# Two-layer trunk: stick-breaking attention, then gated short convolution, with RMS norms

A Trainium2 kernel in raw Bass, and a series of changes to it. Each change is traced through the code, then its result is given.

Five engine programs run side by side and are ordered only by semaphores. Weights arrive in `raw`; ScalarE rounds each piece into a `wh` slot, VectorE puts the remainder into `wl`, and TensorE forms three products per tile in PSUM, with `hi_done`, `lo_done` and `piece_used` counting sixteen pieces per iteration. Layer 0 loops over sixteen heads, projecting head h while the softplus sums, weights and gate of head h - 1 are finished in buffers carved out of `stage0` and `stage1`. Layer 1 loops over sixteen channel tiles with a three-tap convolution and a gate. For each layer the squares of its input are summed into `acc`, from which the inverse root mean square is spread into `rs_b`.

## The inputs

The reference program's inputs, by name, type and shape:

~~~text
x: float32 [1, 512, 2048]
positions: int32 [1, 512]
norm_g: float32 [2, 2048]
sb_w_in: float32 [1, 2048, 8192]
sb_w_out: float32 [1, 2048, 2048]
sc_w_in: float32 [1, 2048, 8192]
sc_conv_w: float32 [1, 3, 2048]
sc_conv_b: float32 [1, 2048]
sc_w_out: float32 [1, 2048, 2048]
mla_w_in: float32 [0, 2048, 2880]
mla_q_norm: float32 [0, 512]
mla_w_uq: float32 [0, 512, 3072]
mla_kv_norm: float32 [0, 256]
mla_w_ukv: float32 [0, 256, 4096]
mla_qn_nope: float32 [0, 128]
mla_qn_rope: float32 [0, 64]
mla_kn_nope: float32 [0, 128]
mla_kn_rope: float32 [0, 64]
mla_w_out: float32 [0, 2048, 2048]
ret_w_in: float32 [0, 2048, 12288]
ret_out_norm: float32 [0, 4096]
ret_w_out: float32 [0, 4096, 2048]
~~~

## The kernel

This version passes the check below.

~~~python
from contextlib import ExitStack
import numpy as np
import concourse.bass as bass
import concourse.mybir as mybir
from concourse.alu_op_type import AluOpType as ALU
ACT = mybir.ActivationFunctionType
F32 = mybir.dt.float32
F32R = mybir.dt.float32r
P = 128
SEQ = 512
D = 2048
KT = D // P
TB = SEQ // P
EPS = 1e-6
MASKED = -1e30
QSCALE = float(P) ** -0.5
PIECE = 512
PIECES = 16
STEPS = KT // 4
WSLOTS = 4
RAWSLOTS = 2
IN0 = 0
OUT0 = IN0 + KT * PIECES
IN1 = OUT0 + STEPS * PIECES
OUT1 = IN1 + KT * PIECES
Z_AT = {3: 0, 2: 512, 0: 896, 1: 1024}
Z_COLS = 1280
AT_PSUM = [0, 512, 1024, 1280]
AT_SBUF = [0, 512, 896, 1152]
AT_FROM = [0, 128, 256, 256]
AT_COLS = 1408
BANKS = [0, 1, 6, 7]
BANK_Z = 2
BANK_O = 5
BANK_RS = 5
G_AT, CW_AT, CB_AT, PARAMS = 0, 2 * KT, 5 * KT, 6 * KT
def wait(engine, semaphore, value):
    if isinstance(value, int) and value <= 0:
        return
    engine.wait_ge(semaphore, value)
def trunk(nc, x_t, params, sb_w_in, sb_w_out, sc_w_in, sc_w_out, x1_t, out_t):
    x_v, x1_v, out_v = (a.rearrange("(k p) t -> p k t", p=P) for a in (x_t, x1_t, out_t))
    w_in = [w[0].rearrange("(k p) n -> p k n", p=P) for w in (sb_w_in, sc_w_in)]
    w_out = [w[0].rearrange("(k p) n -> p k n", p=P) for w in (sb_w_out, sc_w_out)]
    with ExitStack() as ctx:
        def sb(name, shape, dt=F32):
            return ctx.enter_context(nc.sbuf_tensor(name, shape, dt))
        def sem(name):
            return ctx.enter_context(nc.semaphore(name))
        xh = sb("x_high", [P, KT, SEQ], F32R)
        xl = sb("x_low", [P, KT, SEQ], F32R)
        yh = sb("y_high", [P, KT, SEQ], F32R)
        yl = sb("y_low", [P, KT, SEQ], F32R)
        raw = sb("w_raw", [P, RAWSLOTS, 2 * PIECE])
        wh = sb("w_high", [P, WSLOTS, PIECE], F32R)
        wl = sb("w_low", [P, WSLOTS, PIECE], F32R)
        stage0 = sb("stage0", [P, 2 * Z_COLS])
        stage1 = sb("stage1", [P, 4 * SEQ])
        qh, ql, kh, kl, vh, vl = (sb(n, [P, SEQ], F32R) for n in ("q_high", "q_low", "k_high", "k_low", "v_high", "v_low"))
        ah = sb("a_high", [P, AT_COLS], F32R)
        al = sb("a_low", [P, AT_COLS], F32R)
        ident = sb("ident", [P, P])
        ones = sb("ones", [P, P])
        mask = sb("mask", [P, 3, P])
        rs_b = sb("rs_b", [P, SEQ])
        rs2_b = sb("rs2_b", [P, SEQ])
        diag = sb("diag", [P, SEQ])
        sq = sb("sq", [P, 2, SEQ])
        prm = sb("prm", [P, PARAMS])
        rsn = sb("rsn", [P, 5, TB])
        ps = ctx.enter_context(nc.psum_tensor("ps", [P, 8, 512], F32))
        acc = rs2_b
        stage = [stage0[:, 0:1024], stage0[:, 1024:2048], stage1[:, 0:1024], stage1[:, 1024:2048]]
        ta = stage0[:, 0:Z_COLS]
        tb_ = stage0[:, Z_COLS:2 * Z_COLS]
        f = stage1[:, 0:SEQ]
        fv = stage1[:, SEQ:2 * SEQ]
        gs = stage1[:, 2 * SEQ:3 * SEQ]
        ge = stage1[:, 3 * SEQ:4 * SEQ]
        cu = stage0[:, 0:SEQ + 2]
        t1 = stage0[:, SEQ + 2:2 * SEQ + 2]
        cv = stage0[:, 2 * SEQ + 2:3 * SEQ + 2]
        bb = stage0[:, 3 * SEQ + 2:4 * SEQ + 2]
        res = [fv, stage0[:, Z_COLS:Z_COLS + SEQ], stage0[:, Z_COLS + SEQ:Z_COLS + 2 * SEQ], stage0[:, 0:SEQ]]
        z = ps[:, BANK_Z:BANK_Z + 3, :].rearrange("p b n -> p (b n)")
        landed = [sem(f"landed{i}") for i in range(RAWSLOTS)]
        hi_done, lo_done, piece_used = sem("hi_done"), sem("lo_done"), sem("piece_used")
        params_landed, zeroed, consts = sem("params_landed"), sem("zeroed"), sem("consts")
        x_landed = [sem(f"x_landed{i}") for i in range(4)]
        r_landed = [sem(f"r_landed{i}") for i in range(4)]
        stored = [sem(f"stored{i}") for i in range(4)]
        x_hi, x_lo = sem("x_hi"), sem("x_lo")
        squared, summed, cleared = sem("squared"), sem("summed"), sem("cleared")
        ssq_done, rs_steps, rs_root, rs_sum = sem("ssq_done"), sem("rs_steps"), sem("rs_root"), sem("rs_sum")
        proj_read = sem("proj_read")
        qk_hi, qk_lo = sem("qk_hi"), sem("qk_lo")
        v_t, v_hi, v_lo = sem("v_t"), sem("v_hi"), sem("v_lo")
        z_done, z_masked, softplus, logits = sem("z_done"), sem("z_masked"), sem("softplus"), sem("logits")
        a_done, a_t, a_hi, a_lo = sem("a_done"), sem("a_t"), sem("a_hi"), sem("a_lo")
        gate_act, gate_steps, conv_steps = sem("gate_act"), sem("gate_steps"), sem("conv_steps")
        av_done, y_read, y_hi, y_lo = sem("av_done"), sem("y_read"), sem("y_hi"), sem("y_lo")
        x1_ready = sem("x1_ready")
        block = ctx.enter_context(nc.Block())
        def raw_piece(slot, out):
            load = raw[:, slot // 2 % RAWSLOTS, :]
            if out:
                return load.rearrange("p (k n) -> p k n", k=4)[:, :, P * (slot % 2):P * (slot % 2 + 1)]
            return load[:, PIECE * (slot % 2):PIECE * (slot % 2 + 1)].rearrange("p (k n) -> p k n", k=4)
        def split_piece(w, slot):
            return w[:, slot % WSLOTS, :].rearrange("p (k n) -> p k n", k=4)
        RS_STEPS = 8
        @block.sync
        def _(sp):
            def load(n0, part, src):
                wait(sp, lo_done, n0 + 2 * part - 2)
                sp.dma_start(raw[:, part % RAWSLOTS, :].rearrange("p (k n) -> p k n", n=src.shape[-1]), src)\
                  .then_inc(landed[part % RAWSLOTS], 16)
            def in_loads(layer, n0, tile, parts=range(8)):
                for part in parts:
                    col = (part // 2) * D + tile * P
                    load(n0, part, w_in[layer][:, 8 * (part % 2):8 * (part % 2) + 8, bass.ds(col, P)])
            def x_load(i):
                wait(sp, squared, 2 * i - 6)
                wait(sp, x_lo, 2 * i - 6)
                sp.dma_start(stage[i % 4].rearrange("p (k n) -> p k n", k=2), x_v[:, 2 * i:2 * i + 2, :]).then_inc(x_landed[i % 4], 16)
            def residual_load(layer, tile):
                if tile >= 4:
                    sp.wait_ge(stored[tile % 4], 16 * (STEPS * layer + tile // 4))
                    if layer == 0:
                        sp.wait_ge(x_lo, KT + tile - 3)
                        sp.wait_ge(squared, KT + tile - 3)
                elif layer == 0:
                    sp.wait_ge((v_t, a_done, a_done, a_t)[tile], KT)
                else:
                    sp.wait_ge(stored[tile], 16 * STEPS)
                    sp.wait_ge(y_lo, 2 * KT)
                sp.dma_start(res[tile % 4], (x_v, x1_v)[layer][:, tile, :]).then_inc(r_landed[tile % 4], 16)
            def store(layer, tile):
                sp.wait_ge(x1_ready, KT * layer + tile + 1)
                sp.dma_start((x1_v, out_v)[layer][:, tile, :], res[tile % 4]).then_inc(stored[tile % 4], 16)
            def beside(layer, part):
                step, part = divmod(part, 8)
                for i in range(4):
                    if step and part == 2 + i // 2:
                        store(layer, 4 * step - 4 + i)
                    if step < STEPS and part == 5:
                        residual_load(layer, 4 * step + i)
            def out_phase(layer, n0):
                for part in range(8 * STEPS):
                    kt, col = 4 * (part % 8 // 2), 4 * P * (part // 8) + 2 * P * (part % 2)
                    load(n0 + PIECES * (part // 8), part % 8, w_out[layer][:, kt:kt + 4, col:col + 2 * P])
                    beside(layer, part)
            sp.dma_start(prm[:, :], params).then_inc(params_landed, 16)
            x_load(0)
            in_loads(0, IN0, 0, [0])
            for i in range(1, 4):
                x_load(i)
            in_loads(0, IN0, 0, [1])
            for i in range(4, 8):
                x_load(i)
            in_loads(0, IN0, 0, range(2, 8))
            with sp.Fori(1, KT) as h:
                in_loads(0, IN0 + PIECES * h, h)
            out_phase(0, OUT0)
            for part in range(8):
                in_loads(1, IN1, 0, [part])
                beside(0, 8 * STEPS + part)
            with sp.Fori(1, KT) as t:
                in_loads(1, IN1 + PIECES * t, t)
            out_phase(1, OUT1)
            for part in range(8 * STEPS, 8 * STEPS + 4):
                beside(1, part)
            for i in range(4):
                sp.wait_ge(stored[i], 2 * 16 * STEPS)
        @block.gpsimd
        def _(pool):
            pool.memset(ident[:, :], 0.0).then_inc(zeroed, 1)
            pool.memset(mask[:, :, :], 0.0).then_inc(zeroed, 1)
            pool.memset(ones[:, :], 1.0).then_inc(consts, 1)
            pool.wait_ge(zeroed, 2)
            pool.affine_select(out=ident[:, :], in_=ident[:, :], compare_op=ALU.not_equal, fill=1.0, base=0,
                               pattern=[[-1, P]], channel_multiplier=1).then_inc(consts, 1)
            pool.affine_select(out=mask[:, :, :], in_=mask[:, :, :], compare_op=ALU.is_ge, fill=MASKED, base=-1,
                               pattern=[[0, 3], [-1, P]], channel_multiplier=1).then_inc(consts, 1)
            pool.memset(ah[:, AT_SBUF[3]:AT_SBUF[3] + P].bitcast(F32), 0.0).then_inc(consts, 1)
            pool.memset(al[:, AT_SBUF[3]:AT_SBUF[3] + P].bitcast(F32), 0.0).then_inc(consts, 1)
            for kt in range(KT):
                if kt % 2 == 0:
                    pool.wait_ge(x_landed[kt // 2 % 4], 16 * (kt // 8 + 1))
                wait(pool, summed, kt - 1)
                x = stage[kt // 2 % 4][:, SEQ * (kt % 2):SEQ * (kt % 2 + 1)]
                pool.tensor_tensor(sq[:, kt % 2, :], x, x, ALU.mult).then_inc(squared, 1)
        @block.scalar
        def _(act):
            def hi(n0, slot, out=False):
                load = slot // 2
                if slot % 2 == 0:
                    act.wait_ge(landed[load % RAWSLOTS], landed_value(n0, load))
                wait(act, piece_used, n0 + slot - WSLOTS + 1)
                nc.scalar.copy(split_piece(wh, slot), raw_piece(slot, out)).then_inc(hi_done, 1)
            def landed_value(n0, load):
                return n0 * 4 + 16 * (load // 2 + 1)
            def softplus_tail(j):
                act.wait_ge(z_masked, j + 1)
                nc.scalar.activation(ta, z[:, 0:Z_COLS], ACT.Abs).then_inc(softplus, 1)
                act.wait_ge(softplus, 3 * j + 1)
                nc.scalar.activation(ta, ta, ACT.Exp, scale=-1.0).then_inc(softplus, 1)
                act.wait_ge(softplus, 3 * j + 2)
                nc.scalar.activation(ta, ta, ACT.Ln, bias=1.0).then_inc(softplus, 1)
            def weights(j):
                act.wait_ge(logits, 3 * j + 3)
                nc.scalar.activation(ta, tb_, ACT.Exp).then_inc(a_done, 1)
            def gate_exp(j):
                act.wait_ge(proj_read, 4 * j + 4)
                nc.scalar.activation(ge, gs, ACT.Exp, scale=-1.0).then_inc(gate_act, 1)
            def v_high(j):
                act.wait_ge(v_t, j + 1)
                nc.scalar.copy(vh[:, :], ps[:, BANK_O, :]).then_inc(v_hi, 1)
            def q_high(h):
                act.wait_ge(proj_read, 4 * h + 1)
                nc.scalar.copy(qh[:, :], f).then_inc(qk_hi, 1)
            def k_high(h):
                act.wait_ge(proj_read, 4 * h + 2)
                nc.scalar.copy(kh[:, :], f).then_inc(qk_hi, 1)
            def a_high(j):
                act.wait_ge(a_t, j + 1)
                nc.scalar.copy(ah[:, 0:896], z[:, 0:896])
                nc.scalar.copy(ah[:, 896:1152], z[:, 1024:1280])
                nc.scalar.copy(ah[:, 1280:1408], z[:, 1280:1408]).then_inc(a_hi, 1)
            def y_high(j, i):
                act.wait_ge(y_read, i + 1)
                nc.scalar.copy(yh[:, bass.ds(j, 1), :].rearrange("p a n -> p (a n)"), f).then_inc(y_hi, 1)
            def x_high(kt):
                if kt % 2 == 0:
                    act.wait_ge(x_landed[kt // 2 % 4], 16 * (kt // 8 + 1))
                x = stage[kt // 2 % 4][:, SEQ * (kt % 2):SEQ * (kt % 2 + 1)]
                nc.scalar.activation(xh[:, kt, :], x, ACT.Copy, scale=prm[:, G_AT + kt:G_AT + kt + 1]).then_inc(x_hi, 1)
            def x1_high(m, i):
                act.wait_ge(x1_ready, m + 1)
                nc.scalar.activation(xh[:, bass.ds(m, 1), :].rearrange("p a n -> p (a n)"), res[i], ACT.Copy,
                                     scale=prm[:, bass.ds(G_AT + KT + m, 1)]).then_inc(x_hi, 1)
                act.wait_ge(summed, KT + m - 1)
                nc.scalar.activation(sq[:, i % 2, :], res[i], ACT.Square).then_inc(squared, 1)
            def root(layer):
                act.wait_ge(rs_steps, RS_STEPS * layer + 1)
                nc.scalar.activation(rsn[:, 1, :], rsn[:, 0, :], ACT.Sqrt).then_inc(rs_root, 1)
            act.wait_ge(params_landed, 16)
            for slot in range(PIECES):
                if slot < 4:
                    for kt in range(4 * slot, 4 * slot + 4):
                        x_high(kt)
                hi(IN0, slot)
                if slot == 9:
                    root(0)
                if slot == 12:
                    q_high(0)
                if slot == 13:
                    k_high(0)
            def attend(slot, j, i):
                if slot == 0:
                    softplus_tail(j)
                if slot == 4:
                    gate_exp(j)
                if slot == 5:
                    weights(j)
                if slot == 6:
                    v_high(j)
                if slot == 8:
                    a_high(j)
                if slot == 12:
                    y_high(j, i)
            with act.Fori(1, KT) as h:
                for slot in range(PIECES):
                    hi(IN0 + PIECES * h, slot)
                    if slot == 7:
                        q_high(h)
                    if slot == 11:
                        k_high(h)
                    attend(slot, h - 1, h - 1)
            for slot in range(PIECES):
                hi(OUT0, slot, out=True)
                attend(slot, KT - 1, KT - 1)
            with act.Fori(1, STEPS) as s:
                for slot in range(PIECES):
                    hi(OUT0 + PIECES * s, slot, out=True)
                    if slot < 4:
                        x1_high(4 * s - 4 + slot, slot)
            def gate_silu(t):
                act.wait_ge(proj_read, 4 * (KT + t) + 4)
                nc.scalar.activation(ge, gs, ACT.Silu).then_inc(gate_act, 1)
            for slot in range(PIECES):
                hi(IN1, slot)
                if slot < 4:
                    x1_high(KT - 4 + slot, slot)
                if slot == 7:
                    root(1)
            with act.Fori(1, KT) as t:
                for slot in range(PIECES):
                    hi(IN1 + PIECES * t, slot)
                    if slot == 3:
                        gate_silu(t - 1)
                    if slot == 4:
                        y_high(t - 1, KT + t - 1)
            for slot in range(PIECES):
                hi(OUT1, slot, out=True)
                if slot == 3:
                    gate_silu(KT - 1)
                if slot == 4:
                    y_high(KT - 1, 2 * KT - 1)
            with act.Fori(1, STEPS) as s:
                for slot in range(PIECES):
                    hi(OUT1 + PIECES * s, slot, out=True)
        @block.vector
        def _(dve):
            def lo(n0, slot, out=False):
                dve.wait_ge(hi_done, n0 + slot + 1)
                nc.vector.tensor_tensor(split_piece(wl, slot), raw_piece(slot, out), split_piece(wh, slot).bitcast(F32),
                                        ALU.subtract).then_inc(lo_done, 1)
            def clear_sum(n):
                nc.vector.memset(acc[:, :], 0.0).then_inc(cleared, 1)
                dve.wait_ge(cleared, n)
            def add_squares(n, i):
                dve.wait_ge(squared, n + 1)
                wait(dve, summed, n)
                nc.vector.tensor_tensor(acc[:, :], acc[:, :], sq[:, i, :], ALU.add).then_inc(summed, 1)
            def x_low(kt):
                dve.wait_ge(x_hi, kt + 1)
                x = stage[kt // 2 % 4][:, SEQ * (kt % 2):SEQ * (kt % 2 + 1)]
                nc.vector.scalar_tensor_tensor(xl[:, kt, :], x, prm[:, G_AT + kt:G_AT + kt + 1], xh[:, kt, :].bitcast(F32),
                                               ALU.mult, ALU.subtract).then_inc(x_lo, 1)
            def residual(n1, i, rounds):
                dve.wait_ge(piece_used, n1 - 3 + i)
                dve.wait_ge(r_landed[i], 16 * rounds)
                nc.vector.tensor_tensor(res[i], ps[:, BANKS[i], :], res[i], ALU.add).then_inc(x1_ready, 1)
            def x1_low(m, i):
                dve.wait_ge(x_hi, KT + m + 1)
                nc.vector.scalar_tensor_tensor(xl[:, bass.ds(m, 1), :].rearrange("p a n -> p (a n)"), res[i],
                                               prm[:, bass.ds(G_AT + KT + m, 1)],
                                               xh[:, bass.ds(m, 1), :].rearrange("p a n -> p (a n)").bitcast(F32),
                                               ALU.mult, ALU.subtract).then_inc(x_lo, 1)
            def x1_split(slot, n1, m0, rounds):
                if slot < 4:
                    residual(n1, slot, rounds)
                if 0 < slot < 5:
                    x1_low(m0 + slot - 1, slot - 1)
                    add_squares(KT + m0 + slot - 1, (slot - 1) % 2)
            def inverse_rms(layer):
                n = RS_STEPS * layer
                tot, root, inv, tmp, fac = (rsn[:, i, :] for i in range(5))
                dve.wait_ge(ssq_done, layer + 1)
                nc.vector.tensor_scalar(tot, ps[:, BANK_RS, 0:TB], 1.0 / D, EPS, ALU.mult, ALU.add).then_inc(rs_steps, 1)
                dve.wait_ge(rs_root, layer + 1)
                nc.vector.reciprocal(inv, root).then_inc(rs_steps, 1)
                dve.wait_ge(rs_steps, n + 2)
                nc.vector.tensor_tensor(tmp, inv, inv, ALU.mult).then_inc(rs_steps, 1)
                dve.wait_ge(rs_steps, n + 3)
                nc.vector.tensor_tensor(fac, tmp, tot, ALU.mult).then_inc(rs_steps, 1)
                dve.wait_ge(rs_steps, n + 4)
                nc.vector.tensor_scalar(fac, fac, -0.5, 1.5, ALU.mult, ALU.add).then_inc(rs_steps, 1)
                dve.wait_ge(rs_steps, n + 5)
                nc.vector.tensor_tensor(inv, inv, fac, ALU.mult).then_inc(rs_steps, 1)
                dve.wait_ge(rs_steps, n + 6)
                for t in range(TB):
                    last = nc.vector.tensor_scalar(diag[:, t * P:(t + 1) * P], ident[:, :], inv[:, t:t + 1], None, ALU.mult)
                last.then_inc(rs_steps, 1)
            def spread_rms(layer):
                n = RS_STEPS * layer
                dve.wait_ge(rs_sum, layer + 1)
                nc.vector.tensor_copy(rs_b[:, :], ps[:, BANK_RS, :]).then_inc(rs_steps, 1)
                dve.wait_ge(rs_steps, n + 8)
                if layer == 1:
                    nc.vector.tensor_tensor(rs2_b[:, :], rs_b[:, :], rs_b[:, :], ALU.mult).then_inc(rs_steps, 1)
                    dve.wait_ge(rs_steps, n + 9)
            def q_read(h):
                dve.wait_ge(piece_used, PIECES * h + 4)
                wait(dve, y_lo, h - 1)
                nc.vector.scalar_tensor_tensor(f, ps[:, BANKS[0], :], QSCALE, rs_b[:, :], ALU.mult, ALU.mult).then_inc(proj_read, 1)
            def q_low(h):
                dve.wait_ge(qk_hi, 2 * h + 1)
                nc.vector.tensor_tensor(ql[:, :], f, qh[:, :].bitcast(F32), ALU.subtract).then_inc(qk_lo, 1)
            def k_read(h):
                dve.wait_ge(piece_used, PIECES * h + 8)
                dve.wait_ge(qk_lo, 2 * h + 1)
                nc.vector.tensor_tensor(f, ps[:, BANKS[1], :], rs_b[:, :], ALU.mult).then_inc(proj_read, 1)
            def k_low(h):
                dve.wait_ge(qk_hi, 2 * h + 2)
                nc.vector.tensor_tensor(kl[:, :], f, kh[:, :].bitcast(F32), ALU.subtract).then_inc(qk_lo, 1)
            def v_read(h):
                dve.wait_ge(piece_used, PIECES * h + 12)
                nc.vector.tensor_tensor(fv, ps[:, BANKS[2], :], rs_b[:, :], ALU.mult).then_inc(proj_read, 1)
            def g_read(j):
                dve.wait_ge(piece_used, PIECES * j + 16)
                wait(dve, y_read, j)
                nc.vector.tensor_tensor(gs, ps[:, BANKS[3], :], rs_b[:, :], ALU.mult).then_inc(proj_read, 1)
            def mask_z(h):
                dve.wait_ge(z_done, h + 1)
                d3 = z[:, 384:1536].rearrange("p (a n) -> p a n", n=384)[:, :, 0:P]
                nc.vector.tensor_tensor(d3, d3, mask[:, :, :], ALU.add)
                d0 = z[:, Z_AT[0]:Z_AT[0] + P]
                nc.vector.tensor_tensor(d0, d0, mask[:, 0, :], ALU.add).then_inc(z_masked, 1)
            def softplus_sum(j):
                dve.wait_ge(softplus, 3 * j + 3)
                nc.vector.scalar_tensor_tensor(tb_, z[:, 0:Z_COLS], 0.0, ta, ALU.max, ALU.add).then_inc(logits, 1)
            def cumulate(j, blocks):
                if 3 in blocks:
                    dve.wait_ge(logits, 3 * j + 1)
                for i in blocks:
                    c0, n = Z_AT[i], P * (i + 1)
                    term = tb_[:, c0:c0 + n][:, ::-1]
                    last = nc.vector.tensor_tensor_scan(ta[:, c0:c0 + n][:, ::-1], term, term, 0.0, ALU.add, ALU.max)
                if 1 in blocks:
                    last.then_inc(logits, 1)
            def subtract(j):
                dve.wait_ge(logits, 3 * j + 2)
                nc.vector.tensor_tensor(tb_, z[:, 0:Z_COLS], ta, ALU.subtract).then_inc(logits, 1)
            def silu(j):
                dve.wait_ge(gate_act, j + 1)
                nc.vector.tensor_scalar(ge, ge, 1.0, None, ALU.add).then_inc(gate_steps, 1)
                dve.wait_ge(gate_steps, 3 * j + 1)
                nc.vector.reciprocal(ge, ge).then_inc(gate_steps, 1)
                dve.wait_ge(gate_steps, 3 * j + 2)
                nc.vector.tensor_tensor(gs, gs, ge, ALU.mult).then_inc(gate_steps, 1)
            def v_low(j):
                dve.wait_ge(v_hi, j + 1)
                nc.vector.tensor_tensor(vl[:, :], ps[:, BANK_O, :], vh[:, :].bitcast(F32), ALU.subtract).then_inc(v_lo, 1)
            def a_low(j):
                dve.wait_ge(a_hi, j + 1)
                nc.vector.tensor_tensor(al[:, 0:896], z[:, 0:896], ah[:, 0:896].bitcast(F32), ALU.subtract)
                nc.vector.tensor_tensor(al[:, 896:1152], z[:, 1024:1280], ah[:, 896:1152].bitcast(F32), ALU.subtract)
                nc.vector.tensor_tensor(al[:, 1280:1408], z[:, 1280:1408], ah[:, 1280:1408].bitcast(F32),
                                        ALU.subtract).then_inc(a_lo, 1)
            def o_read(j):
                dve.wait_ge(av_done, j + 1)
                dve.wait_ge(gate_steps, 3 * j + 3)
                dve.wait_ge(qk_lo, 2 * KT if isinstance(j, int) and j == KT - 1 else 2 * j + 4)
                nc.vector.tensor_tensor(f, ps[:, BANK_O, :], gs, ALU.mult).then_inc(y_read, 1)
            def y_low(j, i):
                dve.wait_ge(y_hi, i + 1)
                nc.vector.tensor_tensor(yl[:, bass.ds(j, 1), :].rearrange("p a n -> p (a n)"), f,
                                        yh[:, bass.ds(j, 1), :].rearrange("p a n -> p (a n)").bitcast(F32),
                                        ALU.subtract).then_inc(y_lo, 1)
            def attend(slot, j, i):
                if slot == 1:
                    softplus_sum(j)
                if slot == 2:
                    cumulate(j, (3,))
                if slot == 3:
                    g_read(j)
                    cumulate(j, (2, 0, 1))
                if slot == 4:
                    subtract(j)
                if slot == 5:
                    silu(j)
                if slot == 6:
                    v_low(j)
                if slot == 9:
                    a_low(j)
                if slot == 12:
                    o_read(j)
                if slot == 13:
                    y_low(j, i)
            def project(slot, h):
                if slot == 7:
                    q_read(h)
                if slot == 8:
                    q_low(h)
                if slot == 11:
                    k_read(h)
                if slot == 12:
                    k_low(h)
                if slot == 15:
                    v_read(h)
                    mask_z(h)
            clear_sum(1)
            dve.wait_ge(params_landed, 16)
            for slot in range(4):
                for kt in range(4 * slot, 4 * slot + 4):
                    x_low(kt)
                    if kt >= 4:
                        add_squares(kt - 4, kt % 2)
                lo(IN0, slot)
            for slot in range(4, PIECES):
                lo(IN0, slot)
                if slot < 8:
                    add_squares(KT - 8 + slot, slot % 2)
                if slot == 9:
                    dve.wait_ge(consts, 5)
                    inverse_rms(0)
                if slot == 12:
                    spread_rms(0)
                    q_read(0)
                if slot == 13:
                    q_low(0)
                    k_read(0)
                if slot == 14:
                    k_low(0)
                if slot == 15:
                    v_read(0)
                    mask_z(0)
            with dve.Fori(1, KT) as h:
                for slot in range(PIECES):
                    lo(IN0 + PIECES * h, slot)
                    project(slot, h)
                    attend(slot, h - 1, h - 1)
            for slot in range(PIECES):
                lo(OUT0, slot, out=True)
                attend(slot, KT - 1, KT - 1)
            clear_sum(2)
            with dve.Fori(1, STEPS) as s:
                for slot in range(PIECES):
                    lo(OUT0 + PIECES * s, slot, out=True)
                    x1_split(slot, OUT0 + PIECES * s, 4 * s - 4, s)
            def b_read(t):
                dve.wait_ge(piece_used, IN1 + PIECES * t + 4)
                dve.wait_ge(conv_steps, 4 * t + 1)
                nc.vector.tensor_tensor(bb, ps[:, BANKS[0], :], rs_b[:, :], ALU.mult).then_inc(proj_read, 1)
            def c_read(t):
                dve.wait_ge(piece_used, IN1 + PIECES * t + 8)
                nc.vector.tensor_tensor(t1, ps[:, BANKS[1], :], rs2_b[:, :], ALU.mult).then_inc(proj_read, 1)
            def u_read(t):
                dve.wait_ge(piece_used, IN1 + PIECES * t + 12)
                dve.wait_ge(proj_read, 4 * (KT + t) + 2)
                nc.vector.tensor_tensor(cu[:, 2:], ps[:, BANKS[2], :], t1, ALU.mult).then_inc(proj_read, 1)
            def conv(t):
                def tap(i):
                    return prm[:, bass.ds(CW_AT + KT * i + t, 1)]
                dve.wait_ge(proj_read, 4 * (KT + t) + 3)
                dve.wait_ge(y_read, KT + t)
                nc.vector.tensor_scalar(cv, cu[:, 2:], tap(2), prm[:, bass.ds(CB_AT + t, 1)], ALU.mult, ALU.add).then_inc(conv_steps, 1)
                dve.wait_ge(conv_steps, 4 * t + 2)
                nc.vector.scalar_tensor_tensor(cv, cu[:, 1:SEQ + 1], tap(1), cv, ALU.mult, ALU.add).then_inc(conv_steps, 1)
                dve.wait_ge(conv_steps, 4 * t + 3)
                nc.vector.scalar_tensor_tensor(cv, cu[:, 0:SEQ], tap(0), cv, ALU.mult, ALU.add).then_inc(conv_steps, 1)
                dve.wait_ge(conv_steps, 4 * t + 4)
                nc.vector.tensor_tensor(cv, cv, bb, ALU.mult).then_inc(conv_steps, 1)
            def gate_read(t):
                dve.wait_ge(piece_used, IN1 + PIECES * t + 16)
                nc.vector.tensor_tensor(gs, ps[:, BANKS[3], :], rs_b[:, :], ALU.mult).then_inc(proj_read, 1)
            def mix(t):
                dve.wait_ge(gate_act, KT + t + 1)
                dve.wait_ge(conv_steps, 4 * t + 5)
                dve.wait_ge(y_lo, KT + t)
                nc.vector.tensor_tensor(f, cv, ge, ALU.mult).then_inc(y_read, 1)
            def branch(slot, t):
                if slot == 7:
                    b_read(t)
                if slot == 11:
                    c_read(t)
                if slot == 15:
                    u_read(t)
            def branch_end(slot, t):
                if slot == 0:
                    conv(t)
                if slot == 3:
                    gate_read(t)
                if slot == 4:
                    mix(t)
                if slot == 5:
                    y_low(t, KT + t)
            for slot in range(PIECES):
                lo(IN1, slot)
                x1_split(slot, IN1, KT - 4, STEPS)
                if slot == 7:
                    inverse_rms(1)
                if slot == 10:
                    spread_rms(1)
                    for i in range(1, 4):
                        dve.wait_ge(stored[i], 16 * STEPS)
                    nc.vector.memset(cu[:, 0:2], 0.0).then_inc(conv_steps, 1)
                    dve.wait_ge(conv_steps, 1)
                    b_read(0)
                if slot == 11:
                    c_read(0)
                if slot == 15:
                    u_read(0)
            with dve.Fori(1, KT) as t:
                for slot in range(PIECES):
                    lo(IN1 + PIECES * t, slot)
                    branch_end(slot, t - 1)
                    branch(slot, t)
            for slot in range(PIECES):
                lo(OUT1, slot, out=True)
                branch_end(slot, KT - 1)
            with dve.Fori(1, STEPS) as s:
                for slot in range(PIECES):
                    lo(OUT1 + PIECES * s, slot, out=True)
                    if slot < 4:
                        residual(OUT1 + PIECES * s, slot, STEPS + s)
            for i in range(4):
                residual(OUT1 + PIECES * STEPS, i, 2 * STEPS)
        @block.tensor
        def _(pe):
            def three(acc, sh, sl, mh, ml, start, stop):
                nc.tensor.matmul(acc, sh, mh, start=start, stop=False)
                nc.tensor.matmul(acc, sh, ml, start=False, stop=False)
                return nc.tensor.matmul(acc, sl, mh, start=False, stop=stop)
            def piece(n0, slot, mh, ml, split=None, behind=0, out=False):
                pe.wait_ge(lo_done, n0 + slot + 1)
                tile, quarter = (slot % 4, slot // 4) if out else (slot // 4, slot % 4)
                for i in range(4):
                    kt = 4 * quarter + i
                    w = slice(i * P, (i + 1) * P)
                    if split is not None:
                        pe.wait_ge(split, behind + kt + 1)
                    last = three(ps[:, BANKS[tile], :], wh[:, slot % WSLOTS, w], wl[:, slot % WSLOTS, w],
                                 mh[:, kt, :], ml[:, kt, :], kt == 0, kt == KT - 1)
                last.then_inc(piece_used, 1)
            def sum_squares(layer):
                pe.wait_ge(summed, KT * (layer + 1))
                for t in range(TB):
                    last = nc.tensor.matmul(ps[:, BANK_RS, t:t + 1], acc[:, t * P:(t + 1) * P], ones[:, 0:1], start=True, stop=True)
                last.then_inc(ssq_done, 1)
            def spread(layer):
                pe.wait_ge(rs_steps, RS_STEPS * layer + 7)
                nc.tensor.matmul(ps[:, BANK_RS, :], ones[:, :], diag[:, :], start=True, stop=True).then_inc(rs_sum, 1)
            def logits_of(h):
                pe.wait_ge(qk_lo, 2 * h + 2)
                for i in (3, 2, 0, 1):
                    q, n = slice(i * P, (i + 1) * P), P * (i + 1)
                    last = three(z[:, Z_AT[i]:Z_AT[i] + n], qh[:, q], ql[:, q], kh[:, 0:n], kl[:, 0:n], True, True)
                last.then_inc(z_done, 1)
            def v_transpose(h):
                pe.wait_ge(proj_read, 4 * h + 3)
                wait(pe, y_read, h)
                for t in range(TB):
                    last = nc.tensor.transpose(ps[:, BANK_O, t * P:(t + 1) * P], fv[:, t * P:(t + 1) * P], ident[:, :])
                last.then_inc(v_t, 1)
            def a_transpose(j):
                pe.wait_ge(a_done, j + 1)
                for kb in range(TB):
                    for i in range(kb, TB):
                        last = nc.tensor.transpose(z[:, AT_PSUM[kb] + P * (i - kb):AT_PSUM[kb] + P * (i - kb + 1)],
                                                   ta[:, Z_AT[i] + P * kb:Z_AT[i] + P * (kb + 1)], ident[:, :])
                last.then_inc(a_t, 1)
            def output_of(j):
                pe.wait_ge(v_lo, j + 1)
                pe.wait_ge(a_lo, j + 1)
                for kb in range(TB):
                    q0, c0, v = AT_FROM[kb], AT_SBUF[kb], slice(kb * P, (kb + 1) * P)
                    n = SEQ - q0
                    last = three(ps[:, BANK_O, q0:SEQ], vh[:, v], vl[:, v], ah[:, c0:c0 + n], al[:, c0:c0 + n], kb == 0, kb == TB - 1)
                last.then_inc(av_done, 1)
            pe.wait_ge(consts, 5)
            for slot in range(PIECES):
                piece(IN0, slot, xh, xl, x_lo if slot < 4 else None)
                if slot == 8:
                    sum_squares(0)
                if slot == 10:
                    spread(0)
                if slot == 13:
                    logits_of(0)
            v_transpose(0)
            with pe.Fori(1, KT) as h:
                for slot in range(PIECES):
                    if slot == 4:
                        a_transpose(h - 1)
                    if slot == 8:
                        output_of(h - 1)
                    if slot == 12:
                        logits_of(h)
                    if slot % 4 == 0:
                        pe.wait_ge(proj_read, 4 * h - 3 + slot // 4)
                    piece(IN0 + PIECES * h, slot, xh, xl)
                v_transpose(h)
            def out_phase(layer, n0):
                for slot in range(PIECES):
                    if slot == 0:
                        pe.wait_ge(y_lo, KT * layer + KT - 1)
                    if layer == 0 and slot == 4:
                        a_transpose(KT - 1)
                    if layer == 0 and slot == 8:
                        output_of(KT - 1)
                    if slot < 4:
                        pe.wait_ge(proj_read, 4 * KT * (layer + 1) - 3 + slot)
                    if slot == 12:
                        pe.wait_ge(y_lo, KT * (layer + 1))
                    piece(n0, slot, yh, yl, out=True)
                with pe.Fori(1, STEPS) as s:
                    for slot in range(PIECES):
                        if slot < 4:
                            pe.wait_ge(x1_ready, KT * layer + 4 * s - 3 + slot)
                        piece(n0 + PIECES * s, slot, yh, yl, out=True)
            out_phase(0, OUT0)
            for slot in range(PIECES):
                if slot % 4 == 0:
                    pe.wait_ge(x1_ready, KT - 3 + slot // 4)
                piece(IN1, slot, xh, xl, x_lo if slot < 4 else None, KT)
                if slot == 6:
                    sum_squares(1)
                if slot == 8:
                    spread(1)
            with pe.Fori(1, KT) as t:
                for slot in range(PIECES):
                    if slot % 4 == 0:
                        pe.wait_ge(proj_read, 4 * (KT + t) - 3 + slot // 4)
                    piece(IN1 + PIECES * t, slot, xh, xl)
            out_phase(1, OUT1)
def kernel(**inputs):
    import concourse.bacc as bacc
    from concourse.bass_utils import run_bass_kernel_spmd
    def tiles(a):
        return np.asarray(a).reshape(-1, P).T
    arrays = {
        "x_t": np.ascontiguousarray(np.asarray(inputs["x"])[0].T),
        "params": np.ascontiguousarray(np.concatenate(
            [tiles(inputs["norm_g"]), tiles(inputs["sc_conv_w"]), tiles(inputs["sc_conv_b"])], axis=1)),
    }
    for name in ("sb_w_in", "sb_w_out", "sc_w_in", "sc_w_out"):
        arrays[name] = np.ascontiguousarray(inputs[name])
    nc = bacc.Bacc("TRN2", target_bir_lowering=False, num_devices=1)
    args = [nc.dram_tensor(name, a.shape, mybir.dt.from_np(a.dtype), kind="ExternalInput").ap() for name, a in arrays.items()]
    args.append(nc.dram_tensor("x1_t", (D, SEQ), F32, kind="Internal").ap())
    args.append(nc.dram_tensor("out_t", (D, SEQ), F32, kind="ExternalOutput").ap())
    trunk(nc, *args)
    r = run_bass_kernel_spmd(nc, [arrays], core_ids=[0])
    return np.ascontiguousarray(r.results[0]["out_t"].T)[None]
~~~

## The check

Each version is built for the chip and then run in the instruction-level simulator with its race detector on. The run must end, and the outputs must be finite and agree with the reference within bounds. A version can fail by a data race (a PSUM bank conflict among them), a semaphore race, a deadlock, NaN or inf, wrong values, a read of memory that it has not written, or a refusal by the build. The simulator fills memory that was never written with NaN and refuses most reads of bytes that still belong to an earlier tile.

## Change 1, to the kernel above

~~~diff
--- before.py
+++ after.py
@@ -101,6 +101,10 @@
         av_done, y_read, y_hi, y_lo = sem("av_done"), sem("y_read"), sem("y_hi"), sem("y_lo")
         x1_ready = sem("x1_ready")
         block = ctx.enter_context(nc.Block())
+        def x_tile(kt):
+            return stage[kt // 2 % 4][:, SEQ * (kt % 2):SEQ * (kt % 2 + 1)]
+        def squares_of(kt):
+            return (sq[:, 0, :], sq[:, 1, :], diag[:, :], rs_b[:, :])[kt % 4]
         def raw_piece(slot, out):
             load = raw[:, slot // 2 % RAWSLOTS, :]
             if out:
@@ -151,8 +155,8 @@
                     load(n0 + PIECES * (part // 8), part % 8, w_out[layer][:, kt:kt + 4, col:col + 2 * P])
                     beside(layer, part)
             sp.dma_start(prm[:, :], params).then_inc(params_landed, 16)
+            in_loads(0, IN0, 0, [0])
             x_load(0)
-            in_loads(0, IN0, 0, [0])
             for i in range(1, 4):
                 x_load(i)
             in_loads(0, IN0, 0, [1])
@@ -184,12 +188,16 @@
                                pattern=[[0, 3], [-1, P]], channel_multiplier=1).then_inc(consts, 1)
             pool.memset(ah[:, AT_SBUF[3]:AT_SBUF[3] + P].bitcast(F32), 0.0).then_inc(consts, 1)
             pool.memset(al[:, AT_SBUF[3]:AT_SBUF[3] + P].bitcast(F32), 0.0).then_inc(consts, 1)
-            for kt in range(KT):
+            pool.wait_ge(cleared, 1)
+            for kt in range(KT // 2):
+                pool.wait_ge(squared, kt + 1)
+                wait(pool, summed, kt)
+                pool.tensor_tensor(acc[:, :], acc[:, :], squares_of(kt), ALU.add).then_inc(summed, 1)
+            for kt in range(KT // 2, KT):
                 if kt % 2 == 0:
-                    pool.wait_ge(x_landed[kt // 2 % 4], 16 * (kt // 8 + 1))
-                wait(pool, summed, kt - 1)
-                x = stage[kt // 2 % 4][:, SEQ * (kt % 2):SEQ * (kt % 2 + 1)]
-                pool.tensor_tensor(sq[:, kt % 2, :], x, x, ALU.mult).then_inc(squared, 1)
+                    pool.wait_ge(x_landed[kt // 2 % 4], 32)
+                pool.wait_ge(summed, kt - 3)
+                pool.tensor_tensor(squares_of(kt), x_tile(kt), x_tile(kt), ALU.mult).then_inc(squared, 1)
         @block.scalar
         def _(act):
             def hi(n0, slot, out=False):
@@ -233,8 +241,10 @@
             def x_high(kt):
                 if kt % 2 == 0:
                     act.wait_ge(x_landed[kt // 2 % 4], 16 * (kt // 8 + 1))
-                x = stage[kt // 2 % 4][:, SEQ * (kt % 2):SEQ * (kt % 2 + 1)]
-                nc.scalar.activation(xh[:, kt, :], x, ACT.Copy, scale=prm[:, G_AT + kt:G_AT + kt + 1]).then_inc(x_hi, 1)
+                nc.scalar.activation(xh[:, kt, :], x_tile(kt), ACT.Copy, scale=prm[:, G_AT + kt:G_AT + kt + 1]).then_inc(x_hi, 1)
+                if kt < KT // 2:
+                    wait(act, summed, kt - 3)
+                    nc.scalar.activation(squares_of(kt), x_tile(kt), ACT.Square).then_inc(squared, 1)
             def x1_high(m, i):
                 act.wait_ge(x1_ready, m + 1)
                 nc.scalar.activation(xh[:, bass.ds(m, 1), :].rearrange("p a n -> p (a n)"), res[i], ACT.Copy,
@@ -244,12 +254,14 @@
             def root(layer):
                 act.wait_ge(rs_steps, RS_STEPS * layer + 1)
                 nc.scalar.activation(rsn[:, 1, :], rsn[:, 0, :], ACT.Sqrt).then_inc(rs_root, 1)
+            act.wait_ge(cleared, 1)
+            nc.scalar.copy(rsn[:, 1, :], acc[:, 0:TB])
             act.wait_ge(params_landed, 16)
             for slot in range(PIECES):
+                hi(IN0, slot)
                 if slot < 4:
                     for kt in range(4 * slot, 4 * slot + 4):
                         x_high(kt)
-                hi(IN0, slot)
                 if slot == 9:
                     root(0)
                 if slot == 12:
@@ -319,14 +331,13 @@
             def clear_sum(n):
                 nc.vector.memset(acc[:, :], 0.0).then_inc(cleared, 1)
                 dve.wait_ge(cleared, n)
-            def add_squares(n, i):
+            def add_squares(n, squares):
                 dve.wait_ge(squared, n + 1)
                 wait(dve, summed, n)
-                nc.vector.tensor_tensor(acc[:, :], acc[:, :], sq[:, i, :], ALU.add).then_inc(summed, 1)
+                nc.vector.tensor_tensor(acc[:, :], acc[:, :], squares, ALU.add).then_inc(summed, 1)
             def x_low(kt):
                 dve.wait_ge(x_hi, kt + 1)
-                x = stage[kt // 2 % 4][:, SEQ * (kt % 2):SEQ * (kt % 2 + 1)]
-                nc.vector.scalar_tensor_tensor(xl[:, kt, :], x, prm[:, G_AT + kt:G_AT + kt + 1], xh[:, kt, :].bitcast(F32),
+                nc.vector.scalar_tensor_tensor(xl[:, kt, :], x_tile(kt), prm[:, G_AT + kt:G_AT + kt + 1], xh[:, kt, :].bitcast(F32),
                                                ALU.mult, ALU.subtract).then_inc(x_lo, 1)
             def residual(n1, i, rounds):
                 dve.wait_ge(piece_used, n1 - 3 + i)
@@ -343,7 +354,7 @@
                     residual(n1, slot, rounds)
                 if 0 < slot < 5:
                     x1_low(m0 + slot - 1, slot - 1)
-                    add_squares(KT + m0 + slot - 1, (slot - 1) % 2)
+                    add_squares(KT + m0 + slot - 1, sq[:, (slot - 1) % 2, :])
             def inverse_rms(layer):
                 n = RS_STEPS * layer
                 tot, root, inv, tmp, fac = (rsn[:, i, :] for i in range(5))
@@ -474,15 +485,14 @@
             clear_sum(1)
             dve.wait_ge(params_landed, 16)
             for slot in range(4):
+                lo(IN0, slot)
                 for kt in range(4 * slot, 4 * slot + 4):
                     x_low(kt)
-                    if kt >= 4:
-                        add_squares(kt - 4, kt % 2)
-                lo(IN0, slot)
             for slot in range(4, PIECES):
                 lo(IN0, slot)
                 if slot < 8:
-                    add_squares(KT - 8 + slot, slot % 2)
+                    for kt in (2 * slot, 2 * slot + 1):
+                        add_squares(kt, squares_of(kt))
                 if slot == 9:
                     dve.wait_ge(consts, 5)
                     inverse_rms(0)
~~~

The change moves the first eight squares to ScalarE and their sums to GpSimd, keeps squares in four buffers including diag and rs_b, calls hi and lo before x_high and x_low, and adds an early copy into rsn. Two things are to be checked: whether every add into acc follows the previous one across GpSimd and VectorE, and whether each squares_of buffer is rewritten only after its sum has read it.

`clear_sum(1)` zeroes `acc`, and GpSimd passes `pool.wait_ge(cleared, 1)` before its first add. GpSimd adds squares 0 to 7; VectorE adds 8 to 15 in slots 4 to 7. Add kt waits for `summed` at kt and raises it by one, so VectorE's add 8 needs all eight GpSimd increments. ScalarE's early copy of `acc` precedes its first Square in a queue that the Trainium skill (PSUM — Partial Sum Buffer) calls strict FIFO, and add 0 waits for that Square. The accesses to `acc` form one chain.

GpSimd reaches square 8 after waiting for `squared` at 8, so `squared` at kt + 1 always means that square kt is written. `squares_of` repeats every four; square kt, from 4 on, waits for `summed` at kt - 3, the increment of add kt - 4. Square 12 needs 9, which VectorE's add 8 supplies, and of GpSimd's squares add 8 needs only square 8, so no circle forms. Later writes of `diag` and `rs_b` follow TensorE's `summed` wait for 16. Each buffer has been read before it is rewritten.

Verdict: it passes the check.

Result: the version passed the check.

## Change 2, to the kernel above

~~~diff
--- before.py
+++ after.py
@@ -373,7 +373,7 @@
                     dve.wait_ge(rs_steps, n + 9)
             def q_read(h):
                 dve.wait_ge(piece_used, PIECES * h + 4)
-                wait(dve, y_lo, h - 1)
+                wait(dve, z_masked, h)
                 nc.vector.scalar_tensor_tensor(f, ps[:, BANKS[0], :], QSCALE, rs_b[:, :], ALU.mult, ALU.mult).then_inc(proj_read, 1)
             def q_low(h):
                 dve.wait_ge(qk_hi, 2 * h + 1)
@@ -390,7 +390,7 @@
                 nc.vector.tensor_tensor(fv, ps[:, BANKS[2], :], rs_b[:, :], ALU.mult).then_inc(proj_read, 1)
             def g_read(j):
                 dve.wait_ge(piece_used, PIECES * j + 16)
-                wait(dve, y_read, j)
+                dve.wait_ge(z_masked, j + 1)
                 nc.vector.tensor_tensor(gs, ps[:, BANKS[3], :], rs_b[:, :], ALU.mult).then_inc(proj_read, 1)
             def mask_z(h):
                 dve.wait_ge(z_done, h + 1)
~~~

The change replaces the waits on y_lo in q_read and on y_read in g_read with waits on z_masked. Two things are to be checked: whether z_masked at j + 1 is reached only after o_read of the previous head has read gs, and whether z_masked at h is reached only after y_high and y_low have read the f that q_read overwrites.

`mask_z` alone raises `z_masked`, once per head, so count j + 1 belongs to `mask_z(j)` in slot 15 of iteration j. `o_read(j - 1)`, the last reader of `gs`, was queued on VectorE in slot 12 of that iteration. The Trainium skill (PSUM — Partial Sum Buffer) calls this queue strict FIFO, with attached increments firing on completion. ScalarE's `gate_exp(j - 1)` also read `gs`, and `silu(j - 1)` waited for its `gate_act` in slot 5. `g_read(j)` therefore overwrites a `gs` that nobody reads; for j = 15 it needs 16, and sixteen heads give sixteen increments.

`q_read(h)` runs in slot 7 of iteration h. Head h - 2 used `f` in iteration h - 1: `o_read` wrote it in slot 12, `y_high` read it, and `y_low` read it in slot 13 after `y_hi` reached h - 1. `mask_z(h - 1)` follows in slot 15 and raises `z_masked` to h. At h = 1, `k_low(0)` in slot 14 waited for `qk_hi` at 2, covering `k_high(0)`, and `mask_z(0)` comes after it. Both readers of `f` precede the count.

Verdict: it passes the check.

Result: the version passed the check.

## Change 3, on top of change 1

~~~diff
--- before.py
+++ after.py
@@ -254,8 +254,8 @@
             def root(layer):
                 act.wait_ge(rs_steps, RS_STEPS * layer + 1)
                 nc.scalar.activation(rsn[:, 1, :], rsn[:, 0, :], ACT.Sqrt).then_inc(rs_root, 1)
-            act.wait_ge(cleared, 1)
-            nc.scalar.copy(rsn[:, 1, :], acc[:, 0:TB])
+            act.wait_ge(zeroed, 2)
+            nc.scalar.copy(rsn[:, 1, :], mask[:, 0, 0:TB])
             act.wait_ge(params_landed, 16)
             for slot in range(PIECES):
                 hi(IN0, slot)
~~~

The change makes ScalarE's early copy into rsn read mask once zeroed reaches 2, where it read acc once cleared reached 1. Two things are to be checked: whether the copy's read of mask is ordered against every GpSimd write of mask, and whether the clearing of acc is still ordered before the first add into it without ScalarE's wait on cleared.

GpSimd writes `mask` twice: a memset that raises `zeroed`, and the `affine_select` that fills in `MASKED`. Between them stands `pool.wait_ge(zeroed, 2)`. ScalarE's copy waits for the same count, `act.wait_ge(zeroed, 2)`, so one event releases both engines. The select on `ident` goes first, then the select on `mask` rewrites all 3 x 128 columns, and neither waits for anything from ScalarE. The copy reads `mask[:, 0, 0:TB]`, four of those columns, and raises no semaphore. Its read is ordered after the memset and unordered against the second write: a race on `mask`.

`clear_sum(1)` raises `cleared`, and GpSimd, which performs add 0, has its own `pool.wait_ge(cleared, 1)`. Adds 1 to 15 chain on `summed`, and ScalarE writes `squares_of(kt)` buffers, none of which is `acc`. The clearing stays ordered without ScalarE's wait.

The copied columns land in `rsn[:, 1, :]`, which `root(0)` rewrites before `rs_root` lets `reciprocal` read them. A chip's output would not change; the checker's ordering rule is what breaks.

Verdict: it fails with a data race.

Result: the version failed with a data race.

~~~text
RaceCondition: Single-core race (core 0)
WRITE(mask) without proper synchronization with prior op READ(mask) which is Activation instruction #1, but this WRITE is only synchronized with Activation instructions through #0.
Prior Instruction I-592 : ACT TensorCopy wait:S[zeroed]>=2 out=[dt.float32@rsn_set+4:[[20, 128], [1, 4]]] in=[dt.float32@mask_set:[[384, 128], [1, 4]]] 
Current Instruction I-540 :  PL TensorScalarAffineSelect out=[dt.float32@mask_set:[[384, 128], [1, 384]]] in=[R[Pool_val_-246811958_541], dt.float32@mask_set:[[384, 128], [1, 384]]] base=-1 pattern=[[0, 3], [-1, 128]] channel_multiplier=1 compare_op=AluOpType.is_ge fill_value=nan  update:S[consts]++1
~~~
